# Attention units walked in plain order (context tile first, then each latent tile), with unused names dropped and semaphore declarations regrouped

A Trainium2 kernel in raw Bass, reviewed for correctness before it was run.

## The reference

~~~python
import jax, jax.numpy as jnp
from jax import lax
import numpy as np
D_MODEL = 1024
BATCH = 1
SEQ = 128
DEPTH = 1
DEC_BATCH = 1
DEC_SEQ = 512
PAST_LEN = 128
GRID_W = 64
M_HEADS = 8
M_DK = 64
M_DV = 128
M_WIDTH = M_HEADS * M_DV
CHUNK = 64
A_HEADS = 16
KV_HEADS = 4
GROUP = A_HEADS // KV_HEADS
HEAD_DIM = 64
A_WIDTH = A_HEADS * HEAD_DIM
ROPE_THETA = 10000.0
Q_BLOCK = 128
D_FF = 2816
N_MOD = 9
EPS = 1e-6
MIX_SIZES = (M_HEADS * M_DK, M_HEADS * M_DK, M_WIDTH, M_WIDTH, 4 * M_HEADS,
             A_WIDTH, KV_HEADS * HEAD_DIM, KV_HEADS * HEAD_DIM, 2 * D_MODEL)
D_PROJ = sum(MIX_SIZES)
kernel_name = "hybrid_mlstm_gqa_flow_step"
def rms_norm(x, gain):
    xf = x.astype(jnp.float32)
    y = xf * lax.rsqrt(jnp.mean(xf * xf, axis=-1, keepdims=True) + EPS)
    return (y * gain.astype(jnp.float32)).astype(x.dtype)
def swiglu(h, w_in, w_out):
    a, b = jnp.split(h @ w_in, 2, axis=-1)
    return (jax.nn.silu(a) * b) @ w_out
def axial_rope(x):
    B, T, H, hd = x.shape
    rows = T // GRID_W
    r, c = jnp.meshgrid(jnp.arange(rows), jnp.arange(GRID_W), indexing="ij")
    pos = jnp.stack([r.reshape(-1), c.reshape(-1)], axis=-1).astype(jnp.float32)
    half = hd // 2
    pairs = half // 2
    inv_freq = ROPE_THETA ** (-jnp.arange(pairs, dtype=jnp.float32) / pairs)
    ang = pos[:, :, None] * inv_freq
    cos = jnp.cos(ang)[None, :, None]
    sin = jnp.sin(ang)[None, :, None]
    xf = x.astype(jnp.float32).reshape(B, T, H, 2, half)
    x1, x2 = xf[..., :pairs], xf[..., pairs:]
    out = jnp.concatenate([x1 * cos - x2 * sin, x2 * cos + x1 * sin], axis=-1)
    return out.reshape(B, T, H, hd).astype(x.dtype)
def block_attention(q, k, v):
    B, T, H, hd = q.shape
    nb = T // Q_BLOCK
    qb = jnp.moveaxis(q.reshape(B, nb, Q_BLOCK, KV_HEADS, GROUP, hd), 1, 0)
    scale = hd ** -0.5
    def one_block(qi):
        s = jnp.einsum("bqkgd,bskd->bkgqs", qi, k).astype(jnp.float32) * scale
        p = jax.nn.softmax(s, axis=-1).astype(v.dtype)
        return jnp.einsum("bkgqs,bskd->bqkgd", p, v)
    o = lax.map(one_block, qb)
    return jnp.moveaxis(o, 0, 1).reshape(B, T, H, hd)
def mlstm_scan(q, k, v, log_f, log_i, C0, n0, m0):
    B, H, T, DK = q.shape
    DV = v.shape[-1]
    nc = T // CHUNK
    def to_chunks(a):
        return jnp.moveaxis(a.reshape(B, H, nc, CHUNK, *a.shape[3:]), 2, 0)
    xs = tuple(to_chunks(a) for a in (q, k, v, log_f, log_i))
    lower = jnp.tril(jnp.ones((CHUNK, CHUNK), dtype=bool))
    def step(carry, inp):
        C, n, m = carry
        qc, kc, vc, fc, ic = inp
        b = jnp.cumsum(fc, axis=-1)
        dmat = jnp.where(lower, b[..., :, None] - b[..., None, :] + ic[..., None, :], -jnp.inf)
        inter = b + m[..., None]
        m_t = jnp.maximum(inter, jnp.max(dmat, axis=-1))
        w_inter = jnp.exp(inter - m_t)
        s = jnp.einsum("bhtd,bhsd->bhts", qc, kc) * jnp.exp(dmat - m_t[..., None])
        num = (w_inter[..., None] * jnp.einsum("bhtd,bhde->bhte", qc, C)
               + jnp.einsum("bhts,bhse->bhte", s, vc))
        den = w_inter * jnp.einsum("bhtd,bhd->bht", qc, n) + jnp.sum(s, axis=-1)
        h = num / jnp.maximum(jnp.abs(den), jnp.exp(-m_t))[..., None]
        b_last = b[..., -1]
        g = b_last[..., None] - b + ic
        m_new = jnp.maximum(b_last + m, jnp.max(g, axis=-1))
        a_prev = jnp.exp(b_last + m - m_new)
        kw = kc * jnp.exp(g - m_new[..., None])[..., None]
        C_new = a_prev[..., None, None] * C + jnp.einsum("bhsd,bhse->bhde", kw, vc)
        n_new = a_prev[..., None] * n + jnp.sum(kw, axis=2)
        return (C_new, n_new, m_new), h
    (C, n, m), hs = lax.scan(step, (C0, n0, m0), xs)
    h = jnp.moveaxis(hs, 0, 2).reshape(B, H, T, DV)
    return h, C, n, m
def mlstm_bidir(q, k, v, gates, C0, n0, m0):
    hs, Cs, ns, ms = [], [], [], []
    for d in range(2):
        log_i = jnp.moveaxis(gates[:, :, d, 0], 1, 2)
        log_f = jax.nn.log_sigmoid(jnp.moveaxis(gates[:, :, d, 1], 1, 2))
        seq = (q, k, v, log_f, log_i)
        if d == 1:
            seq = tuple(jnp.flip(a, axis=2) for a in seq)
        h, C, n, m = mlstm_scan(*seq, C0[:, d], n0[:, d], m0[:, d])
        if d == 1:
            h = jnp.flip(h, axis=2)
        hs.append(h); Cs.append(C); ns.append(n); ms.append(m)
    return hs[0] + hs[1], jnp.stack(Cs, 1), jnp.stack(ns, 1), jnp.stack(ms, 1)
def token_mixer(h, w_in, gate_bias, m_norm, qk_norm, w_bm, w_ba, w_out, ctx):
    B, T, _ = h.shape
    f32 = jnp.float32
    idx = np.cumsum(MIX_SIZES)[:-1].tolist()
    mq, mk, mv, mo, mg, aq, ak, av, bg = jnp.split(h @ w_in, idx, axis=-1)
    mq = jnp.transpose(mq.reshape(B, T, M_HEADS, M_DK), (0, 2, 1, 3)).astype(f32) * (M_DK ** -0.5)
    mk = jnp.transpose(mk.reshape(B, T, M_HEADS, M_DK), (0, 2, 1, 3)).astype(f32)
    mv = jnp.transpose(mv.reshape(B, T, M_HEADS, M_DV), (0, 2, 1, 3)).astype(f32)
    mg = mg.reshape(B, T, 2, 2, M_HEADS).astype(f32) + gate_bias.astype(f32)
    if ctx is None:
        C0 = jnp.zeros((B, 2, M_HEADS, M_DK, M_DV), f32)
        n0 = jnp.zeros((B, 2, M_HEADS, M_DK), f32)
        m0 = jnp.zeros((B, 2, M_HEADS), f32)
    else:
        C0, n0, m0 = (a.astype(f32) for a in ctx[2:])
    hm, C, n, m = mlstm_bidir(mq, mk, mv, mg, C0, n0, m0)
    hm = rms_norm(jnp.transpose(hm, (0, 2, 1, 3)), m_norm.reshape(M_HEADS, M_DV))
    hm = (hm * jax.nn.sigmoid(mo.reshape(B, T, M_HEADS, M_DV).astype(f32))).reshape(B, T, M_WIDTH)
    aq = rms_norm(aq.reshape(B, T, A_HEADS, HEAD_DIM), qk_norm[0])
    ak = rms_norm(ak.reshape(B, T, KV_HEADS, HEAD_DIM), qk_norm[1])
    av = av.reshape(B, T, KV_HEADS, HEAD_DIM)
    if ctx is None:
        k_all, v_all = ak, av
    else:
        aq = axial_rope(aq)
        k_all = jnp.concatenate([axial_rope(ak), ctx[0].astype(ak.dtype)], axis=1)
        v_all = jnp.concatenate([av, ctx[1].astype(av.dtype)], axis=1)
    ha = block_attention(aq, k_all, v_all).reshape(B, T, A_WIDTH)
    g = jax.nn.sigmoid(bg.reshape(B, T, 2, D_MODEL))
    y = g[:, :, 0] * (hm.astype(h.dtype) @ w_bm) + g[:, :, 1] * (ha @ w_ba)
    return y @ w_out, (ak, av, C, n, m)
def trunk_layer(x, mod, n_pre, n_post, f_in, f_out, mix_w, ctx):
    sh0, sc0, g0, sh1, sc1, g1, sh2, sc2, g2 = jnp.split(mod, N_MOD, axis=-1)
    h = rms_norm(x, n_pre[0]) * (1 + sc0) + sh0
    x = x + 0.5 * g0 * rms_norm(swiglu(h, f_in[0], f_out[0]), n_post[0])
    h = rms_norm(x, n_pre[1]) * (1 + sc1) + sh1
    y, st = token_mixer(h, *mix_w, ctx)
    x = x + g1 * rms_norm(y, n_post[1])
    h = rms_norm(x, n_pre[2]) * (1 + sc2) + sh2
    x = x + 0.5 * g2 * rms_norm(swiglu(h, f_in[1], f_out[1]), n_post[2])
    return x, st
def setup_inputs(seed: int = 0) -> dict:
    key = jax.random.key(seed)
    ks = jax.random.split(key, 24)
    nrm = jax.random.normal
    f_bias_base = jnp.stack([jnp.zeros((M_HEADS,)), jnp.linspace(3.0, 6.0, M_HEADS)])
    return {
        "x_prompt": nrm(ks[0], (BATCH, SEQ, D_MODEL), jnp.float32),
        "x_sample": nrm(ks[1], (DEC_BATCH, DEC_SEQ, D_MODEL), jnp.float32),
        "c": nrm(ks[2], (DEC_BATCH, D_MODEL), jnp.float32),
        "cache_k": nrm(ks[3], (DEC_BATCH, DEPTH, PAST_LEN, KV_HEADS, HEAD_DIM), jnp.float32),
        "cache_v": nrm(ks[4], (DEC_BATCH, DEPTH, PAST_LEN, KV_HEADS, HEAD_DIM), jnp.float32),
        "state_C": 0.5 * nrm(ks[5], (DEC_BATCH, DEPTH, 2, M_HEADS, M_DK, M_DV), jnp.float32),
        "state_n": 0.5 * nrm(ks[6], (DEC_BATCH, DEPTH, 2, M_HEADS, M_DK), jnp.float32),
        "state_m": 0.5 * nrm(ks[7], (DEC_BATCH, DEPTH, 2, M_HEADS), jnp.float32),
        "c_ctx": nrm(ks[8], (D_MODEL,), jnp.float32),
        "w_mod": 0.5 * D_MODEL ** -0.5 * nrm(ks[9], (DEPTH, D_MODEL, N_MOD * D_MODEL), jnp.float32),
        "b_mod": 0.02 * nrm(ks[10], (DEPTH, N_MOD * D_MODEL), jnp.float32),
        "norm_pre": 1.0 + 0.05 * nrm(ks[11], (DEPTH, 3, D_MODEL), jnp.float32),
        "norm_post": 1.0 + 0.05 * nrm(ks[12], (DEPTH, 3, D_MODEL), jnp.float32),
        "ffn_w_in": D_MODEL ** -0.5 * nrm(ks[13], (DEPTH, 2, D_MODEL, 2 * D_FF), jnp.float32),
        "ffn_w_out": D_FF ** -0.5 * nrm(ks[14], (DEPTH, 2, D_FF, D_MODEL), jnp.float32),
        "w_in_mix": D_MODEL ** -0.5 * nrm(ks[15], (DEPTH, D_MODEL, D_PROJ), jnp.float32),
        "mlstm_gate_bias": f_bias_base + 0.1 * nrm(ks[16], (DEPTH, 2, 2, M_HEADS), jnp.float32),
        "mlstm_norm": 1.0 + 0.05 * nrm(ks[17], (DEPTH, M_WIDTH), jnp.float32),
        "qk_norm": 1.0 + 0.05 * nrm(ks[18], (DEPTH, 2, HEAD_DIM), jnp.float32),
        "w_branch_m": M_WIDTH ** -0.5 * nrm(ks[19], (DEPTH, M_WIDTH, D_MODEL), jnp.float32),
        "w_branch_a": A_WIDTH ** -0.5 * nrm(ks[20], (DEPTH, A_WIDTH, D_MODEL), jnp.float32),
        "w_out": D_MODEL ** -0.5 * nrm(ks[21], (DEPTH, D_MODEL, D_MODEL), jnp.float32),
    }
def reference(x_prompt, x_sample, c, cache_k, cache_v, state_C, state_n, state_m, c_ctx,
              w_mod, b_mod, norm_pre, norm_post, ffn_w_in, ffn_w_out, w_in_mix,
              mlstm_gate_bias, mlstm_norm, qk_norm, w_branch_m, w_branch_a, w_out):
    y_prompt = x_prompt
    y_sample = x_sample
    ks_, vs_, Cs_, ns_, ms_ = [], [], [], [], []
    for l in range(DEPTH):
        mix_w = (w_in_mix[l], mlstm_gate_bias[l], mlstm_norm[l], qk_norm[l],
                 w_branch_m[l], w_branch_a[l], w_out[l])
        mod_ctx = (jax.nn.silu(c_ctx) @ w_mod[l] + b_mod[l])[None, None, :]
        mod_lat = (jax.nn.silu(c) @ w_mod[l] + b_mod[l])[:, None, :]
        y_prompt, (k_new, v_new, C_new, n_new, m_new) = trunk_layer(
            y_prompt, mod_ctx, norm_pre[l], norm_post[l], ffn_w_in[l], ffn_w_out[l], mix_w, None)
        ks_.append(k_new); vs_.append(v_new)
        Cs_.append(C_new); ns_.append(n_new); ms_.append(m_new)
        ctx = (cache_k[:, l], cache_v[:, l], state_C[:, l], state_n[:, l], state_m[:, l])
        y_sample, _ = trunk_layer(
            y_sample, mod_lat, norm_pre[l], norm_post[l], ffn_w_in[l], ffn_w_out[l], mix_w, ctx)
    dt = x_prompt.dtype
    new_cache_k = jnp.stack(ks_, axis=1)
    new_cache_v = jnp.stack(vs_, axis=1)
    new_state_C = jnp.stack(Cs_, axis=1).astype(dt)
    new_state_n = jnp.stack(ns_, axis=1).astype(dt)
    new_state_m = jnp.stack(ms_, axis=1).astype(dt)
    return (y_prompt, y_sample, new_cache_k, new_cache_v, new_state_C, new_state_n, new_state_m)
_drawn_inputs = setup_inputs
def setup_inputs(seed=0):
    import zlib
    import numpy as np
    out = dict(_drawn_inputs(seed))
    spreads = {}
    factors = {'cache_k': 4.358,
     'cache_v': 3.71,
     'state_C': 4.986,
     'state_n': 8.0,
     'state_m': 8.0,
     'norm_post': 2.973,
     'mlstm_norm': 4.148}
    for name, (base, spread) in spreads.items():
        noise = np.random.default_rng([zlib.crc32(name.encode()), seed]).standard_normal(out[name].shape)
        drawn = base * np.exp(spread * noise) if base else spread * noise
        out[name] = __import__('jax').numpy.asarray(drawn.astype(out[name].dtype))
    for name, factor in factors.items():
        out[name] = (out[name] * factor).astype(out[name].dtype)
    return out
~~~

## The kernel before

This version passed the check below.

Parts that the change does not touch are left out, as marked.

~~~python
from contextlib import ExitStack
import numpy as np
import concourse.bass as bass
from concourse import mybir
F32 = mybir.dt.float32
F32R = mybir.dt.float32r
ALU = mybir.AluOpType
ACT = mybir.ActivationFunctionType
AX = mybir.AxisListType
P = 128
D = 1024
KC = D // P
TP, TS = 128, 512
N = TP + TS
LAG = 3
BANK_A = 2
LN_EXP = "natural_log_exp_and_others"
NT = N // P
HALF = N // 2
DFF = 2816
NJ = DFF // P
PHASES = (8, 8, 6)
PAST = 128
H, DK, DV = 8, 64, 128
AH, KVH, HD = 16, 4, 64
GRID_W = 64
EPS = 1e-6
NMOD = 9
MOD_T = 4
MOD_W = MOD_T * P
MOD_FIRST = 2 * KC // MOD_T
MOD_LATER = NMOD * KC // MOD_T - MOD_FIRST
MOD_DVE = 2
MOD_K = ((0, 3), (3, 6), (6, 8))
RAWS = 4
GROUPS = ((0, slice(0, TP)), (1, slice(TP, N)))
L_GATE, L_MQ, L_MK, L_MV, L_AV, L_AK, L_AQ, L_MO, L_BM, L_BA, L_OUT, L_END = np.cumsum(
    [0, 1, 4, 4, 8, 2, 2, 8, 8, 16, 16, 8]).tolist()
FFN_TILES = 2 * NJ + KC * len(PHASES)
T_MIX = FFN_TILES
T_FFN1 = T_MIX + L_END
T_END = T_FFN1 + FFN_TILES
ROW_M, ROW_END = 2 + 2 * NT + 4 + 7, 2 + 2 * NT + 4 + 7 + 4 + 3
QK = L_MO - L_AK
NKC = L_AQ - L_AK
UNITS = NT * 4
HEADS = NT * AH
STATES = ((0, 0), (1, 0), (0, 1), (1, 4), (0, 2), (1, 3), (0, 3), (1, 2))
C_N = 6 * P + 2 * TS
R_N = H * P + 4 * P + P
V_PRE, V_POST, V_MN, V_CC, V_QG, V_KG, V_N = 72, 96, 120, 128, 144, 145, 146
def unit(k):
    q = k // 2
    return (q % 2, q // 2) if q < AH else (q // (AH // 2), q % (AH // 2))
def latents(k):
    return sum(unit(j)[0] > 0 for j in range(k + 1))
class Tile:
    def __init__(self, c, i=0):
        self.c, self.i = c, i
        self.raw, self.slot = c % RAWS, c % 2
        self.n = 4 * i + c
        self.quad = i + c // 4
        self.pair = 2 * i + c // 2
    def plus(self, k):
        return Tile(self.c + k, self.i)
def build(nc, a):
    ctx = ExitStack()
    with ctx:
        def sem(name):
            return ctx.enter_context(nc.semaphore(name))
# ... lines 71 to 162 left out
        psum = ctx.enter_context(nc.psum_tensor("psum", [P, 8, 512], F32))
# ... lines 164 to 173 left out
        def mod_out(n, bank=7):
            return psum[:, bank, n:n + P]
        ld_small, ld_row, ld_x = sem("ld_small"), sem("ld_row"), [sem(f"ld_x{c}") for c in range(NT)]
        raw_in = [sem(f"raw_in{s}") for s in range(RAWS)]
        raw_free = sem("raw_free")
        w_hi = sem("w_hi")
        tile_done = sem("tile_done")
        ev = [sem("ev0"), sem("ev1")]
        mod0_in = [sem(f"mod0_in{s}") for s in range(MOD_FIRST)]
        mod_in = [sem(f"mod_in{s}") for s in range(3)]
        mod0_mul, mod0_ev = sem("mod0_mul"), sem("mod0_ev")
        mod_mul, mod_done, mod_ev = sem("mod_mul"), sem("mod_done"), sem("mod_ev")
        mod_ready = sem("mod_ready")
        vec_t, v_ready, silc_ready = sem("vec_t"), sem("v_ready"), sem("silc_ready")
        post_ready, y_in = sem("post_ready"), sem("y_in")
        ysq_in, sq_sum, ystat_mm = sem("ysq_in"), sem("sq_sum"), sem("ystat_mm")
        x_t, x_ev = sem("x_t"), [sem("x_ev0"), sem("x_ev1")]
        sq_in, stat_mm = sem("sq_in"), sem("stat_mm")
        rb_ln, rb_ready = sem("rb_ln"), sem("rb_ready")
        pre_t, pre_h, pre_hi, h_rdy = sem("pre_t"), sem("pre_h"), [sem("pre_hi0"), sem("pre_hi1")], sem("h_rdy")
        post_t, x_upd = sem("post_t"), sem("x_upd")
        g_hi_s, g_lo_s = sem("g_hi_s"), sem("g_lo_s")
        x_spill, x_back = sem("x_spill"), sem("x_back")
        tr_done, tr_ev = sem("tr_done"), sem("tr_ev")
        row_d, row_a, tok_t, tok_ev = sem("row_d"), sem("row_a"), sem("tok_t"), sem("tok_ev")
        st_in, kw_in, kv_done, st_upd = sem("st_in"), sem("kw_in"), sem("kv_done"), sem("st_upd")
        m_spread = sem("m_spread")
        front, e_min, e_exp, qw_in, s_in = (sem(n) for n in ("front", "e_min", "e_exp", "qw_in", "s_in"))
        nums, den_s, hm_in, ss_in, hm_sc, hm_t, hm_ev = (
            sem(n) for n in ("nums", "den_s", "hm_in", "ss_in", "hm_sc", "hm_t", "hm_ev"))
        ones_v, eps_in, dv = sem("ones_v"), sem("eps_in"), sem("dv")
        qk_st, qk_rb, qk_rs = sem("qk_st"), sem("qk_rb"), sem("qk_rs")
        rope, rope_out, rope_c, y_sum = sem("rope"), sem("rope_out"), sem("rope_c"), sem("y_sum")
        ak_sw = sem("ak_sw")
        ck_in, ck_t, ck_ev = sem("ck_in"), sem("ck_t"), sem("ck_ev")
        sc, nmx, aexp, rcp, p_nrm, atr, pta, ptb, pv, ha_ev = (sem(n) for n in (
            "sc", "nmx", "aexp", "rcp", "p_nrm", "atr", "pta", "ptb", "pv", "ha_ev"))
        mg, mg_hi, mg_lo = sem("mg"), sem("mg_hi"), sem("mg_lo")
        hah, hal, yh, yl = sem("hah"), sem("hal"), sem("yh"), sem("yl")
        ot, oe, out_st, misc_st = sem("ot"), [sem("oe0"), sem("oe1")], sem("out_st"), sem("misc_st")
        block = ctx.enter_context(nc.Block())
        @block.sync
        def _(sp):
            def load(t, src, nk=KC):
                sp.wait_ge(raw_free, t.n + 1)
                sp.dma_start(raw[t.raw][:, 0:nk, :].rearrange("p k c -> p (k c)"), src).then_inc(raw_in[t.raw], 16)
            def load_mod(n, part):
                lo, hi = MOD_K[part]
                if not (isinstance(n, int) and n == 0):
# ... lines 223 to 300 left out
            sp.dma_start(a["o_m"].rearrange("a b d h -> h (a b d)"), mout[:, :],
                         allow_slow_non_contiguous=True).then_inc(misc_st, 16)
            sp.wait_ge(st_upd, 2)
            for d in range(2):
                sp.dma_start(a["o_C"][0, 0, d].rearrange("(j g) k v -> (g k) j v", g=2),
                             cp[:, d, :, 0:DV]).then_inc(misc_st, 16)
                sp.dma_start(a["o_n"][0, 0, d].rearrange("(j g) (k o) -> (g k) j o", g=2, o=1),
                             cp[:, d, :, DV:DV + 1], allow_slow_non_contiguous=True).then_inc(misc_st, 16)
            sp.wait_ge(hm_ev, UNITS)
            sp.wait_ge(misc_st, 16 * 5)
            for r in range(2):
                sp.dma_start(ck2[:, :, r, :], a["cache_k"].rearrange("s (g d) -> s g d", g=KVH)).then_inc(ck_in, 16)
            sp.dma_start(av[:, NT, :], a["cache_v"]).then_inc(ck_in, 16)
            mix(L_AV + 2, L_AQ + 6)
            sp.wait_ge(rope_out, NKC)
            for hh in range(2):
                sp.dma_start(ak[hh * HD:(hh + 1) * HD, NKC:2 * NKC, :], ak[(1 - hh) * HD:(2 - hh) * HD, 0:NKC, :]).then_inc(ak_sw, 16)
            mix(L_AQ + 6, L_MO + 2)
            sp.wait_ge(ck_ev, 2)
            sp.dma_start(a["o_k"], ko[:, :]).then_inc(misc_st, 16)
            sp.wait_ge(tr_ev, 14)
            sp.dma_start(a["o_v"], av[:, 0, :]).then_inc(misc_st, 16)
            sp.wait_ge(misc_st, 16 * 7)
            sp.wait_ge(x_spill, 16)
            sp.dma_start(x[:, :, :].rearrange("p k n -> p (k n)"), a["x_keep"]).then_inc(x_back, 16)
            mix(L_MO + 2, L_END)
            ffn(1, T_FFN1)
            for c in range(NT):
                sp.wait_ge(oe[c % 2], c // 2 + 1)
                dst = a["o_yp"][0] if c == 0 else a["o_ys"][0, (c - 1) * P:c * P]
                sp.dma_start(dst, otok[c][:, :]).then_inc(out_st, 16)
            sp.wait_ge(out_st, 16 * NT)
        @block.tensor
        def _(pe):
# ... lines 335 to 383 left out
            def stats_y(n):
                for part, src in enumerate((rb, sq[(KC - 1) % 2])):
                    if part == 0:
                        pe.wait_ge(sq_sum, (KC - 2) * (n + 1))
                    else:
                        pe.wait_ge(ysq_in, KC * (n + 1))
                    for h in range(2):
                        last = mm(half_out(2, h), ones_d, src[:, h * HALF:(h + 1) * HALF],
                                  start=(part == 0), stop=(part == 1))
                last.then_inc(ystat_mm, 1)
            def stats(n):
                for k in range(KC):
# ... lines 396 to 496 left out
            def spread_m(n):
# ... lines 498 to 504 left out
                for hh in range(2):
                    last = mm(bc[:, :, hh, :], sel1[:, 2 * j + hh, :], nm[:, :, tok], start=True, stop=True)
                last.then_inc(m_spread, 1)
            def front_of(n):
                c, j = n // 4, n % 4
                tok = slice(c * P, (c + 1) * P)
                if n >= 1:
                    pe.wait_ge(s_in, n)
                if c > 0:
                    mm(psum[:, 5, P:3 * P].rearrange("p (d t) -> p d t", d=2), sel2[:, j, :], t1[:, :, tok],
                       start=True, stop=True)
                for hh in range(2):
                    half = slice(hh * DK, (hh + 1) * DK)
                    last = mm(psum[:, 5 + hh, 0:P], mk[half, j, tok], mq[half, j, tok], start=True, stop=True)
                last.then_inc(front, 1)
            def nums_of(n):
                c, j = n // 4, n % 4
                pe.wait_ge(s_in, n + 1)
                if n >= 2:
                    pe.wait_ge(hm_in, n - 1)
# ... lines 525 to 555 left out
            def qk_stats(n):
                t = Tile(T_MIX + L_AK + n)
                pe.wait_ge(ev[t.slot], t.pair + 1)
                if n >= 1:
                    pe.wait_ge(qk_rb, n)
                    pe.wait_ge(rope, n)
                for h in range(2):
                    mm(half_out(2, h), ones_h, sq[n % 2][:, h * HALF:(h + 1) * HALF], start=True, stop=True)
                mm(psum[:, 6, :], swap, qk(n)[:, TP:N], start=True, stop=True).then_inc(qk_st, 1)
            for l in range(L_AV, L_MO):
# ... lines 566 to 575 left out
                if l == L_AQ + 3:
                    pe.wait_ge(rope_out, NKC)
                    pe.wait_ge(ck_ev, 1)
                    for n in range(NKC):
                        last = tp(psum[:, 7, n * P:(n + 1) * P], ak[:, n, 0:P], ident)
                    last.then_inc(ck_t, 1)
                if l > L_AK:
                    qk_stats(l - 1 - L_AK)
            qk_stats(QK - 1)
            def scores(k):
                c, m, s = *unit(k), k % 2
                half = slice(s * HD, (s + 1) * HD)
                if k >= 2:
                    pe.wait_ge(aexp, k - 1)
                else:
                    pe.wait_ge(ck_ev, 2)
                    pe.wait_ge(ak_sw, 32)
                    pe.wait_ge(rope_out, QK)
                q = aq[half, m, c * P:(c + 1) * P]
                g = m // 2
                key = g // 2 + (0 if g % 2 == s else NKC)
                if c == 0:
                    last = mm(psum[:, 4 * s, 0:P], q, ak[half, key, 0:TP], start=True, stop=True)
                else:
                    mm(psum[:, 4 * s, :], q, ak[half, key, TP:N], start=True, stop=True)
                    last = mm(psum[:, 4 * s + 1, 0:PAST], q, akc[half, m // 2, :], start=True, stop=True)
                last.then_inc(sc, 1)
            def turn_p(k):
                c, s = unit(k)[0], k % 2
                pe.wait_ge(p_nrm, k + 1)
                if k >= 2:
                    pe.wait_ge(ha_ev, k - 1)
                for b in range(1 if c == 0 else NT):
                    bank, o = (4 * s + 2, b) if b < BANK_A else (4 * s + 3, b - BANK_A)
                    last = tp(psum[:, bank, o * P:(o + 1) * P], sa[s][:, b * P:(b + 1) * P], ident)
                last.then_inc(atr, 1)
            def values(k):
                c, m, s = *unit(k), k % 2
                pe.wait_ge(pta, k + 1)
                if c > 0:
                    pe.wait_ge(ptb, latents(k))
                tiles = [0] if c == 0 else list(range(1, NT + 1))
                for b, v in enumerate(tiles):
                    last = mm(psum[s * HD:(s + 1) * HD, 4 * s + 3, 3 * P:4 * P],
                              av[:, v, (m // 2) * HD:(m // 2 + 1) * HD], sb[s][:, b * P:(b + 1) * P],
                              start=(b == 0), stop=(b == len(tiles) - 1))
                last.then_inc(pv, 1)
            scores(0)
            scores(1)
            for k in range(HEADS):
# ... lines 626 to 647 left out
            for k in range(KC):
                pe.wait_ge(x_upd, 2 * KC + k + 1)
                for c in range(NT - 1):
                    last = tp(flat(c)[:, k * P:(k + 1) * P], x[:, k, c * P:(c + 1) * P], ident)
            last.then_inc(ot, 1)
            pe.wait_ge(oe[0], 1)
            for k in range(KC):
                last = tp(flat(0)[:, k * P:(k + 1) * P], x[:, k, (NT - 1) * P:N], ident)
            last.then_inc(ot, 1)
        @block.scalar
        def _(act):
# ... lines 659 to 665 left out
            def inv_root(n):
                fn(halves(rb[:, :]), both(2), ACT.Ln, bias=epsc[:, 0:1]).then_inc(rb_ln, 1)
                act.wait_ge(rb_ln, n + 1)
                fn(rb[:, :], rb[:, :], ACT.Exp, scale=-0.5).then_inc(rb_ready, 1)
            def stats(n, ready):
                for k in range(KC):
                    ready(k)
                    if k >= 2:
                        act.wait_ge(stat_mm, 8 * n + k - 1)
                    fn(sq[k % 2][:, :], x[:, k, :], ACT.Square).then_inc(sq_in, 1)
                act.wait_ge(stat_mm, 8 * n + KC)
                inv_root(2 * n)
            def square_y(l, m, t):
                act.wait_ge(ev[t.slot], t.pair + 1)
                if m >= 2:
                    act.wait_ge(sq_sum, (KC - 2) * l + max(m - 2, 1))
                else:
                    act.wait_ge(stat_mm, KC * (l + 1))
                fn(sq[m % 2][:, :], y[:, m, :], ACT.Square).then_inc(ysq_in, 1)
                act.wait_ge(ysq_in, KC * l + m + 1)
                for g, cols in GROUPS:
                    last = fn(y[:, m, cols], y[:, m, cols], ACT.Copy, scale=post_s[:, l, m, g:g + 1])
                last.then_inc(y_in, 1)
            def root_y(l):
                act.wait_ge(ystat_mm, l + 1)
                inv_root(2 * l + 1)
            def normed(l):
                for k in range(KC):
                    act.wait_ge(pre_t, 8 * l + k + 1)
                    if k >= 2:
                        act.wait_ge(h_rdy, 8 * l + k - 1)
                    for g, cols in GROUPS:
                        last = fn(sb[k % 2][:, cols], sa[k % 2][:, cols], ACT.Identity,
# ... lines 699 to 715 left out
            def ffn(f, base):
                j0 = 0
                for p, nj in enumerate(PHASES):
                    with act.Fori(0, nj // 2) as i:
                        for u in range(4):
                            t = Tile(base + u, i)
                            s = t.c // 2 % 2
                            if u % 2 == 0:
                                done(t)
                                fn(halves(sa[s][:, :]), both(t.slot), ACT.Silu).then_inc(ev[t.slot], 1)
                                split(t.plus(2))
                            else:
# ... lines 728 to 738 left out
                    if p == len(PHASES) - 1:
                        act.preload_act_table_set(LN_EXP)
                        act.wait_ge(post_ready, 2 * f + 1)
                        for u in range(KC):
                            if u == KC - 1:
# ... lines 744 to 758 left out
            stats(1, lambda k: act.wait_ge(x_upd, k + 1))
            act.wait_ge(mod_ready, 2)
            normed(1)
            for l in range(L_AV):
# ... lines 763 to 780 left out
                if l == L_GATE:
                    act.wait_ge(row_d, 1)
                    fn(t1[:, :, :], t1[:, :, :], ACT.Exp, scale=-1.0).then_inc(row_a, 1)
                    act.wait_ge(row_a, 1)
                    fn(t1[:, :, :], t1[:, :, :], ACT.Ln, bias=epsc[0:H, 1:2]).then_inc(row_a, 1)
                if l == L_MK - 1:
                    act.wait_ge(row_d, ROW_END)
                    fn(ar[:, :, :], ar[:, :, :], ACT.Exp).then_inc(row_a, 1)
                    fn(t1[:, :, :], t1[:, :, :], ACT.Exp).then_inc(row_a, 1)
                    fn(gf[:, :, :], gf[:, :, :], ACT.Exp).then_inc(row_a, 1)
                    fn(gm[:, :, :], gm[:, :, :], ACT.Exp, scale=-1.0).then_inc(row_a, 1)
            def squares(n):
                act.wait_ge(hm_in, n + 1)
                for hh in range(2):
                    last = fn(sq[1][:, (2 * (n % 2) + hh) * P:(2 * (n % 2) + hh + 1) * P], hmt[:, n % 2, hh, :], ACT.Square, accum_out=ss[:, n % 2, hh:hh + 1])
                last.then_inc(ss_in, 1)
                act.wait_ge(ss_in, 3 * n + 1)
                fn(ss[:, n % 2, :], ss[:, n % 2, :], ACT.Ln, bias=epsc[:, 0:1], scale=1.0 / DV).then_inc(ss_in, 1)
                act.wait_ge(ss_in, 3 * n + 2)
                fn(ss[:, n % 2, :], ss[:, n % 2, :], ACT.Exp, scale=-0.5).then_inc(ss_in, 1)
            def store_hm(n):
                c, j = n // 4, n % 4
                act.wait_ge(hm_t, n + 1)
                for hh in range(2):
# ... lines 805 to 808 left out
            for n in range(UNITS):
                act.wait_ge(e_min, n + 1)
                fn(sa[n % 2][:, 0:4 * P], sa[n % 2][:, 0:4 * P], ACT.Exp).then_inc(e_exp, 1)
                if n >= 3:
                    store_hm(n - 3)
# ... lines 814 to 818 left out
            def inv_rms(e):
                act.wait_ge(qk_st, e + 1)
                if e >= 1:
                    act.wait_ge(rope_out, e)
                fn(halves(rb[:, :]), both(2), ACT.Ln, bias=epsc[:, 0:1]).then_inc(qk_rb, 1)
                act.wait_ge(qk_rb, e + 1)
                fn(rb[:, :], rb[:, :], ACT.Exp, scale=-0.5).then_inc(qk_rs, 1)
            for l in range(L_AV, L_MO):
                t = Tile(T_MIX + l)
# ... lines 828 to 834 left out
                    if n >= 2:
                        act.wait_ge(qk_st, n - 1)
                    last = fn(halves(sq[n % 2][:, :]), both(t.slot), ACT.Square)
                last.then_inc(ev[t.slot], 1)
                split(t.plus(2))
                if l > L_AK:
                    inv_rms(l - 1 - L_AK)
            inv_rms(QK - 1)
            def take_p(k):
                c, s = unit(k)[0], k % 2
                act.wait_ge(atr, k + 1)
                if k >= 2:
                    act.wait_ge(pv, k - 1)
                w = P if c == 0 else BANK_A * P
                copy(sb[s][:, 0:w], psum[:, 4 * s + 2, 0:w]).then_inc(pta, 1)
            def store_ha(k):
                c, m, s = *unit(k), k % 2
                half = slice(s * HD, (s + 1) * HD)
                act.wait_ge(pv, k + 1)
                copy(ha[half, m, c * P:(c + 1) * P], psum[half, 4 * s + 3, 3 * P:4 * P]).then_inc(ha_ev, 1)
            def exponentials(k):
                c, s = unit(k)[0], k % 2
                act.wait_ge(nmx, 2 * k + 2)
                if k >= 2:
                    act.wait_ge(atr, k - 1)
                w = P if c == 0 else N
                fn(sa[s][:, 0:w], flat(2 * s)[:, 0:w], ACT.Exp, bias=amax[:, s:s + 1], scale=HD ** -0.5,
                   accum_out=asum[:, s:s + 1]).then_inc(aexp, 1)
            exponentials(0)
            exponentials(1)
            for k in range(HEADS):
# ... lines 866 to 874 left out
            for l in range(L_MO, L_END):
                t = Tile(T_MIX + l)
                done(t)
                if l < L_BM:
                    m = l - L_MO
                    if m >= 2:
                        act.wait_ge(mg, m - 1)
                    fn(halves(sa[m % 2][:, :]), both(t.slot), ACT.Sigmoid).then_inc(ev[t.slot], 1)
                elif l < L_OUT:
                    m, gate = (l - L_BM) % 16 // 2, (l - L_BM) % 2 == 0
                    if gate:
                        if m >= 2:
                            v = t.plus(-3)
                            act.wait_ge(ev[v.slot], v.pair + 1)
                        fn(halves(sa[m % 2][:, :]), both(t.slot), ACT.Sigmoid).then_inc(ev[t.slot], 1)
                else:
                    m = l - L_OUT
# ... lines 892 to 896 left out
                if L_OUT <= l < L_END - 1:
                    act.wait_ge(post_ready, 2)
                    square_y(1, m, t)
                if L_MO < l <= L_BM:
# ... lines 901 to 916 left out
            for c in range(0, NT, 2):
                act.wait_ge(ot, c // (NT - 1) + 1)
                copy(otok[c][:, :], flat(c % (NT - 1))).then_inc(oe[0], 1)
        @block.vector
        def _(dve):
            tt, ts, stt, copy = dve.tensor_tensor, dve.tensor_scalar, dve.scalar_tensor_tensor, dve.tensor_copy
            steps = [0]
            def step(ins):
                steps[0] += 1
                ins.then_inc(dv, 1)
                dve.wait_ge(dv, steps[0])
            def split(t):
                dve.wait_ge(w_hi, t.n + 1)
                tt(wlo[t.slot][:, :, :], raw[t.raw][:, :, :], whi[t.slot][:, :, :].bitcast(F32),
                   ALU.subtract).then_inc(raw_free, 1)
            def done(t):
                dve.wait_ge(tile_done, t.n + 3)
            def inverse(n):
                dve.wait_ge(rb_ready, n + 1)
            def normed(l):
                def low(k):
                    if k % 2:
                        dve.wait_ge(pre_h, 8 * l + k + 1)
                        copy(h_hi[:, k, :], sb[k % 2][:, :]).then_inc(pre_hi[1], 1)
                    dve.wait_ge(pre_hi[k % 2], 4 * l + k // 2 + 1)
                    tt(h_lo[:, k, :], sb[k % 2][:, :], h_hi[:, k, :].bitcast(F32), ALU.subtract).then_inc(h_rdy, 1)
                for k in range(KC):
                    if k >= 2:
                        dve.wait_ge(pre_h, 8 * l + k - 1)
                    tt(sa[k % 2][:, :], x[:, k, :], rb[:, :], ALU.mult).then_inc(pre_t, 1)
                    if k >= 1:
                        low(k - 1)
                low(KC - 1)
            def add_square(l, m):
                dve.wait_ge(ysq_in, KC * l + m + 1)
                if m == 1:
                    tt(rb[:, :], sq[0][:, :], sq[1][:, :], ALU.add).then_inc(sq_sum, 1)
                elif m >= 2:
                    dve.wait_ge(sq_sum, (KC - 2) * l + m - 1)
                    tt(rb[:, :], rb[:, :], sq[m % 2][:, :], ALU.add).then_inc(sq_sum, 1)
            def residual(l):
                def add(k):
                    dve.wait_ge(post_t, 8 * l + k + 1)
                    tt(x[:, k, :], x[:, k, :], sa[k % 2][:, :], ALU.add).then_inc(x_upd, 1)
                for k in range(KC):
                    if k >= 2:
                        dve.wait_ge(x_upd, 8 * l + k - 1)
                    dve.wait_ge(y_in, KC * l + k + 1)
                    tt(sa[k % 2][:, :], y[:, k, :], rb[:, :], ALU.mult).then_inc(post_t, 1)
                    if k >= 1:
# ... lines 967 to 970 left out
            def scales(l, which):
# ... lines 972 to 974 left out
                else:
                    stt(post_s[:, l, :, :], mod[:, (3 * l + 2) * KC:(3 * l + 3) * KC, :], 0.5 if l != 1 else 1.0,
                        per_group(V_POST + l * KC), ALU.mult, ALU.mult).then_inc(post_ready, 1)
            def over_k(w, ks, done_mul, before):
                for k in ks:
# ... lines 980 to 997 left out
            dve.sem_inc(raw_free, RAWS)
            dve.memset(epsc[:, 0:1], EPS).then_inc(eps_in, 1)
            dve.memset(epsc[:, 1:2], 1.0).then_inc(eps_in, 1)
            dve.wait_ge(vec_t, 1)
            copy(vT[:, :], psum[:, 6, 0:V_N]).then_inc(v_ready, 1)
            for k in range(1, KC, 2):
                dve.wait_ge(x_t, k + 1)
                copy(x[:, k, :], flat(1)[:, 0:N]).then_inc(x_ev[1], 1)
            dve.wait_ge(v_ready, 1)
            dve.wait_ge(silc_ready, 1)
            dve.wait_ge(mod0_in[MOD_DVE], 16)
            over_k(mw0[MOD_DVE], range(KC), mod0_mul, 0)
            split(Tile(0))
            split(Tile(1))
            dve.wait_ge(mod_done, 1)
            first = 2 * KC
            tt(mod[:, 0:first, :], mod_out(0)[:, 0:2 * first].rearrange("p (t g) -> p t g", g=2),
               vT[:, 0:first].rearrange("p (t o) -> p t o", o=1).broadcast_to([P, first, 2]), ALU.add).then_inc(mod0_ev, 1)
            dve.wait_ge(mod0_ev, 1)
            take_sums(MOD_DVE * MOD_T, 6)
            dve.wait_ge(mod_ev, 1)
            stt(pre_s[:, 0, :, :], mod[:, KC:2 * KC, :], 1.0, per_group(V_PRE), ALU.add, ALU.mult).then_inc(mod_ready, 1)
            inverse(0)
            dve.wait_ge(x_ev[0], 4)
            dve.wait_ge(x_ev[1], 4)
            normed(0)
            def ffn(f, base):
                it = j0 = 0
                for p, nj in enumerate(PHASES):
                    with dve.Fori(0, nj // 2) as i:
                        for u in range(4):
                            t = Tile(base + u, i)
# ... lines 1030 to 1087 left out
                    base += KC
                    j0 += nj
            ffn(0, 0)
            dve.wait_ge(mod_ev, MOD_LATER + 1)
            scales(1, "post")
            scales(2, "post")
            scales(1, "pre")
            stt(pre_s[:, 2, :, :], mod[:, 7 * KC:8 * KC, :], 1.0, per_group(V_PRE + 2 * KC),
                ALU.add, ALU.mult).then_inc(mod_ready, 1)
            inverse(1)
            residual(0)
            inverse(2)
            dve.wait_ge(x_upd, KC)
            normed(1)
            def take_turned(jb):
                dve.wait_ge(tr_done, jb + 1)
                if jb < 4:
                    dst = mkt[:, :, jb * P:(jb + 1) * P]
                elif jb < 12:
                    dst = vt[:, :, jb - 4, 0:DV]
                else:
# ... lines 1109 to 1160 left out
            for l in range(L_AV):
                split(Tile(T_MIX + l + 2))
                if l == 0:
                    dve.wait_ge(tile_done, 2 + T_MIX)
                    dve.memset(vt[:, :, :, DV:DV + 1], 1.0).then_inc(ones_v, 1)
                    forget()
                if l == 1:
# ... lines 1168 to 1199 left out
            def decays(n):
# ... lines 1201 to 1205 left out
                for d in range(2):
                    for hh in range(2):
                        o = (2 * d + hh) * P
                        last = stt(e[:, d, hh, :], psum[:, 4, o:o + P], tk[:, 0, c, d, 2 * j + hh:2 * j + hh + 1],
                                   mask[d], ALU.add, ALU.min)
                last.then_inc(e_min, 1)
                dve.wait_ge(front, n + 1)
                if c > 0:
                    q = mq[:, j, c * P:(c + 1) * P].rearrange("p (o t) -> p o t", o=1).broadcast_to([P, 2, P])
                    tt(qw[:, n % 2, :, :], q, psum[:, 5, P:3 * P].rearrange("p (d t) -> p d t", d=2), ALU.mult)
                if n >= 2:
                    scale_hm(n - 2)
                dve.wait_ge(e_exp, n + 1)
                for hh in range(2):
                    s = psum[:, 5 + hh, 0:P].rearrange("p (o t) -> p o t", o=1).broadcast_to([P, 2, P])
                    last = tt(e[:, :, hh, :], e[:, :, hh, :], s, ALU.mult)
                last.then_inc(s_in, 1)
            def outputs(n):
                c, j, s = n // 4, n % 4, n % 2
# ... lines 1225 to 1240 left out
                if n >= 2:
                    dve.wait_ge(hm_t, n - 1)
                tt(hmt[:, s, :, :], tmp[:, :, 0, :], tmp[:, :, 1, :], ALU.add).then_inc(hm_in, 1)
            def scale_hm(n):
                dve.wait_ge(ss_in, 3 * n + 3)
                r = ss[:, n % 2, :].rearrange("p (g o) -> p g o", o=1).broadcast_to([P, 2, DV])
                tt(hmt[:, n % 2, :, :], hmt[:, n % 2, :, :], r, ALU.mult).then_inc(hm_sc, 1)
            dve.wait_ge(kv_done, len(STATES))
            dve.wait_ge(st_upd, len(STATES))
# ... lines 1250 to 1256 left out
            def turn_halves(e):
                dst = qk(e)
                lat = dst[:, TP:N]
                dve.wait_ge(qk_st, e + 1)
                tt(sb[0][:, 0:TS], psum[:, 6, :], sin, ALU.mult).then_inc(rope, 1)
                tt(lat, lat, cos, ALU.mult).then_inc(rope_c, 1)
                dve.wait_ge(rope_c, 2 * e + 1)
                tt(lat, lat, sb[0][:, 0:TS], ALU.add).then_inc(rope_c, 1)
                dve.wait_ge(rope_c, 2 * e + 2)
                dve.wait_ge(qk_rs, e + 1)
                tt(dst, dst, rb[:, :], ALU.mult).then_inc(rope_out, 1)
            for l in range(L_AV, L_MO):
                split(Tile(T_MIX + l + 2))
# ... lines 1270 to 1272 left out
                    dve.wait_ge(ck_t, 1)
                    copy(akc[:, :, :].rearrange("p g s -> p (g s)"), psum[:, 7, :]).then_inc(ck_ev, 1)
                if l == L_AQ + 3:
                    dve.wait_ge(ck_t, 2)
                    copy(ko[:, :], psum[:, 7, 0:KVH * HD]).then_inc(ck_ev, 1)
                if l > L_AK:
                    turn_halves(l - 1 - L_AK)
            turn_halves(QK - 1)
            def top(k):
                c, s = unit(k)[0], k % 2
                w = P if c == 0 else N
                dve.wait_ge(sc, k + 1)
                dve.reduce_max(amax[:, s:s + 1], flat(2 * s)[:, 0:w], AX.X).then_inc(nmx, 1)
                dve.wait_ge(nmx, 2 * k + 1)
                ts(amax[:, s:s + 1], amax[:, s:s + 1], -HD ** -0.5, None, ALU.mult).then_inc(nmx, 1)
            def divide(k):
                c, s = unit(k)[0], k % 2
                w = P if c == 0 else N
                dve.wait_ge(aexp, k + 1)
                dve.reciprocal(arec[:, s:s + 1], asum[:, s:s + 1]).then_inc(rcp, 1)
                dve.wait_ge(rcp, k + 1)
                ts(sa[s][:, 0:w], sa[s][:, 0:w], arec[:, s:s + 1], None, ALU.mult).then_inc(p_nrm, 1)
            def take_last(k):
                s = k % 2
                dve.wait_ge(atr, k + 1)
                dve.wait_ge(pv, k - 1)
                copy(sb[s][:, BANK_A * P:N], psum[:, 4 * s + 3, 0:N - BANK_A * P]).then_inc(ptb, 1)
            top(0)
            top(1)
            for k in range(HEADS):
                if k >= 1 and unit(k - 1)[0] > 0:
                    take_last(k - 1)
                divide(k)
                if k + 2 < HEADS:
                    top(k + 2)
            take_last(HEADS - 1)
            def low_m(m):
                dve.wait_ge(mg_hi, m + 1)
                tt(m_lo[:, m, :], sb[m % 2][:, :], m_hi[:, m, :].bitcast(F32), ALU.subtract).then_inc(mg_lo, 1)
            for l in range(L_MO, L_END):
# ... lines 1313 to 1324 left out
                elif l < L_OUT:
# ... lines 1326 to 1333 left out
                    else:
                        done(t)
                        if m >= 2:
                            dve.wait_ge(y_sum, m - 1)
                        else:
                            dve.wait_ge(mg_lo, KC)
                        tt(halves(sb[m % 2][:, :]), halves(sa[m % 2][:, :]), both(t.slot), ALU.mult).then_inc(ev[t.slot], 1)
                        dve.wait_ge(ev[t.slot], t.pair + 1)
                        tt(y[:, m, :], y[:, m, :], sb[m % 2][:, :], ALU.add).then_inc(y_sum, 1)
                if l == L_BA - 1:
                    for k in range(KC):
                        dve.wait_ge(hah, k + 1)
                        tt(m_lo[:, k, :], ha[:, k, :], m_hi[:, k, :].bitcast(F32), ALU.subtract).then_inc(hal, 1)
                if l in (L_OUT - 2, L_OUT - 1):
                    for k in range(KC - 1) if l == L_OUT - 2 else (KC - 1,):
                        dve.wait_ge(yh, k + 1)
                        tt(h_lo[:, k, :], y[:, k, :], h_hi[:, k, :].bitcast(F32), ALU.subtract).then_inc(yl, 1)
                if L_OUT < l < L_END - 1:
                    add_square(1, l - 1 - L_OUT)
            inverse(3)
            dve.wait_ge(x_back, 16)
            residual(1)
            inverse(4)
            dve.wait_ge(x_upd, 2 * KC)
            normed(2)
            ffn(1, T_FFN1)
            inverse(5)
            residual(2)
            for c in range(1, NT, 2):
                dve.wait_ge(ot, 1)
                copy(otok[c][:, :], flat(c)).then_inc(oe[1], 1)
def constants():
    c = np.zeros((P, C_N), np.float32)
    r = np.arange(P)
    c[:, 0:P] = np.eye(P)
    c[:, P:2 * P] = 1.0 / D
# ... lines 1370 to 1390 left out
def lay_out(i):
# ... lines 1392 to 1400 left out
    gates = np.tile(mg.reshape(D, 4, 1, H), (1, 1, 4, 1)).reshape(D, P)
# ... lines 1402 to 1422 left out
OUTS = (("o_yp", (1, TP, D)), ("o_ys", (1, TS, D)), ("o_k", (PAST, KVH * HD)), ("o_v", (PAST, KVH * HD)),
        ("o_C", (1, 1, 2, H, DK, DV)), ("o_n", (1, 1, 2, H, DK)), ("o_m", (1, 1, 2, H)))
def kernel(**inputs):
# ... lines 1426 to 1429 left out
    for name, v in lay_out(inputs).items():
        v = np.ascontiguousarray(v)
        arrays[f"in_{name}"] = v
        a[name] = nc.dram_tensor(f"in_{name}", v.shape, mybir.dt.from_np(v.dtype), kind="ExternalInput").ap()
    for name, shape in OUTS:
        a[name] = nc.dram_tensor(name, shape, F32, kind="ExternalOutput").ap()
    a["x_keep"] = nc.dram_tensor("x_keep", (P, KC * N), F32, kind="Internal").ap()
# ... lines 1437 to 1443 left out
~~~

## The change

The attention phase drops the helper that interleaved context and latent units. It takes the 80 units in straight order instead, with query tile `k // AH` and head pair `k % AH // 2`, so the 16 context units come first. The count of second-half evacuations then becomes the closed form `k + 1 - AH`, and the vector engine starts `take_last` once `k - 1 >= AH`. The rest is tidying: `T_END` and `qw_in` go, `inverse` becomes `root_ready`, semaphores are regrouped by phase, and two long lines are wrapped.

~~~diff
--- before.py
+++ after.py
@@ -38,9 +38,8 @@
     [0, 1, 4, 4, 8, 2, 2, 8, 8, 16, 16, 8]).tolist()
 FFN_TILES = 2 * NJ + KC * len(PHASES)
 T_MIX = FFN_TILES
 T_FFN1 = T_MIX + L_END
-T_END = T_FFN1 + FFN_TILES
 ROW_M, ROW_END = 2 + 2 * NT + 4 + 7, 2 + 2 * NT + 4 + 7 + 4 + 3
 QK = L_MO - L_AK
 NKC = L_AQ - L_AK
 UNITS = NT * 4
@@ -48,13 +47,8 @@
 STATES = ((0, 0), (1, 0), (0, 1), (1, 4), (0, 2), (1, 3), (0, 3), (1, 2))
 C_N = 6 * P + 2 * TS
 R_N = H * P + 4 * P + P
 V_PRE, V_POST, V_MN, V_CC, V_QG, V_KG, V_N = 72, 96, 120, 128, 144, 145, 146
-def unit(k):
-    q = k // 2
-    return (q % 2, q // 2) if q < AH else (q // (AH // 2), q % (AH // 2))
-def latents(k):
-    return sum(unit(j)[0] > 0 for j in range(k + 1))
 class Tile:
     def __init__(self, c, i=0):
         self.c, self.i = c, i
         self.raw, self.slot = c % RAWS, c % 2
@@ -179,39 +173,39 @@
         w_hi = sem("w_hi")
         tile_done = sem("tile_done")
         ev = [sem("ev0"), sem("ev1")]
         mod0_in = [sem(f"mod0_in{s}") for s in range(MOD_FIRST)]
+        mod0_mul, mod0_ev = sem("mod0_mul"), sem("mod0_ev")
         mod_in = [sem(f"mod_in{s}") for s in range(3)]
-        mod0_mul, mod0_ev = sem("mod0_mul"), sem("mod0_ev")
         mod_mul, mod_done, mod_ev = sem("mod_mul"), sem("mod_done"), sem("mod_ev")
-        mod_ready = sem("mod_ready")
-        vec_t, v_ready, silc_ready = sem("vec_t"), sem("v_ready"), sem("silc_ready")
-        post_ready, y_in = sem("post_ready"), sem("y_in")
-        ysq_in, sq_sum, ystat_mm = sem("ysq_in"), sem("sq_sum"), sem("ystat_mm")
-        x_t, x_ev = sem("x_t"), [sem("x_ev0"), sem("x_ev1")]
+        mod_ready, post_ready = sem("mod_ready"), sem("post_ready")
+        vec_t, v_ready, silc_ready, eps_in = sem("vec_t"), sem("v_ready"), sem("silc_ready"), sem("eps_in")
+        x_t, x_ev, dv = sem("x_t"), [sem("x_ev0"), sem("x_ev1")], sem("dv")
         sq_in, stat_mm = sem("sq_in"), sem("stat_mm")
+        ysq_in, sq_sum, ystat_mm, y_in = sem("ysq_in"), sem("sq_sum"), sem("ystat_mm"), sem("y_in")
         rb_ln, rb_ready = sem("rb_ln"), sem("rb_ready")
-        pre_t, pre_h, pre_hi, h_rdy = sem("pre_t"), sem("pre_h"), [sem("pre_hi0"), sem("pre_hi1")], sem("h_rdy")
+        pre_t, pre_h, h_rdy = sem("pre_t"), sem("pre_h"), sem("h_rdy")
+        pre_hi = [sem("pre_hi0"), sem("pre_hi1")]
         post_t, x_upd = sem("post_t"), sem("x_upd")
         g_hi_s, g_lo_s = sem("g_hi_s"), sem("g_lo_s")
         x_spill, x_back = sem("x_spill"), sem("x_back")
         tr_done, tr_ev = sem("tr_done"), sem("tr_ev")
         row_d, row_a, tok_t, tok_ev = sem("row_d"), sem("row_a"), sem("tok_t"), sem("tok_ev")
         st_in, kw_in, kv_done, st_upd = sem("st_in"), sem("kw_in"), sem("kv_done"), sem("st_upd")
-        m_spread = sem("m_spread")
-        front, e_min, e_exp, qw_in, s_in = (sem(n) for n in ("front", "e_min", "e_exp", "qw_in", "s_in"))
+        ones_v = sem("ones_v")
+        m_spread, front, e_min, e_exp, s_in = (sem(n) for n in ("m_spread", "front", "e_min", "e_exp", "s_in"))
         nums, den_s, hm_in, ss_in, hm_sc, hm_t, hm_ev = (
             sem(n) for n in ("nums", "den_s", "hm_in", "ss_in", "hm_sc", "hm_t", "hm_ev"))
-        ones_v, eps_in, dv = sem("ones_v"), sem("eps_in"), sem("dv")
         qk_st, qk_rb, qk_rs = sem("qk_st"), sem("qk_rb"), sem("qk_rs")
-        rope, rope_out, rope_c, y_sum = sem("rope"), sem("rope_out"), sem("rope_c"), sem("y_sum")
-        ak_sw = sem("ak_sw")
+        rope, rope_c, rope_out, ak_sw = sem("rope"), sem("rope_c"), sem("rope_out"), sem("ak_sw")
         ck_in, ck_t, ck_ev = sem("ck_in"), sem("ck_t"), sem("ck_ev")
         sc, nmx, aexp, rcp, p_nrm, atr, pta, ptb, pv, ha_ev = (sem(n) for n in (
             "sc", "nmx", "aexp", "rcp", "p_nrm", "atr", "pta", "ptb", "pv", "ha_ev"))
         mg, mg_hi, mg_lo = sem("mg"), sem("mg_hi"), sem("mg_lo")
         hah, hal, yh, yl = sem("hah"), sem("hal"), sem("yh"), sem("yl")
-        ot, oe, out_st, misc_st = sem("ot"), [sem("oe0"), sem("oe1")], sem("out_st"), sem("misc_st")
+        y_sum = sem("y_sum")
+        ot, oe = sem("ot"), [sem("oe0"), sem("oe1")]
+        out_st, misc_st = sem("out_st"), sem("misc_st")
         block = ctx.enter_context(nc.Block())
         @block.sync
         def _(sp):
             def load(t, src, nk=KC):
@@ -313,9 +307,10 @@
             sp.dma_start(av[:, NT, :], a["cache_v"]).then_inc(ck_in, 16)
             mix(L_AV + 2, L_AQ + 6)
             sp.wait_ge(rope_out, NKC)
             for hh in range(2):
-                sp.dma_start(ak[hh * HD:(hh + 1) * HD, NKC:2 * NKC, :], ak[(1 - hh) * HD:(2 - hh) * HD, 0:NKC, :]).then_inc(ak_sw, 16)
+                sp.dma_start(ak[hh * HD:(hh + 1) * HD, NKC:2 * NKC, :],
+                             ak[(1 - hh) * HD:(2 - hh) * HD, 0:NKC, :]).then_inc(ak_sw, 16)
             mix(L_AQ + 6, L_MO + 2)
             sp.wait_ge(ck_ev, 2)
             sp.dma_start(a["o_k"], ko[:, :]).then_inc(misc_st, 16)
             sp.wait_ge(tr_ev, 14)
@@ -582,9 +577,9 @@
                 if l > L_AK:
                     qk_stats(l - 1 - L_AK)
             qk_stats(QK - 1)
             def scores(k):
-                c, m, s = *unit(k), k % 2
+                c, m, s = k // AH, k % AH // 2, k % 2
                 half = slice(s * HD, (s + 1) * HD)
                 if k >= 2:
                     pe.wait_ge(aexp, k - 1)
                 else:
@@ -600,21 +595,21 @@
                     mm(psum[:, 4 * s, :], q, ak[half, key, TP:N], start=True, stop=True)
                     last = mm(psum[:, 4 * s + 1, 0:PAST], q, akc[half, m // 2, :], start=True, stop=True)
                 last.then_inc(sc, 1)
             def turn_p(k):
-                c, s = unit(k)[0], k % 2
+                c, s = k // AH, k % 2
                 pe.wait_ge(p_nrm, k + 1)
                 if k >= 2:
                     pe.wait_ge(ha_ev, k - 1)
                 for b in range(1 if c == 0 else NT):
                     bank, o = (4 * s + 2, b) if b < BANK_A else (4 * s + 3, b - BANK_A)
                     last = tp(psum[:, bank, o * P:(o + 1) * P], sa[s][:, b * P:(b + 1) * P], ident)
                 last.then_inc(atr, 1)
             def values(k):
-                c, m, s = *unit(k), k % 2
+                c, m, s = k // AH, k % AH // 2, k % 2
                 pe.wait_ge(pta, k + 1)
                 if c > 0:
-                    pe.wait_ge(ptb, latents(k))
+                    pe.wait_ge(ptb, k + 1 - AH)
                 tiles = [0] if c == 0 else list(range(1, NT + 1))
                 for b, v in enumerate(tiles):
                     last = mm(psum[s * HD:(s + 1) * HD, 4 * s + 3, 3 * P:4 * P],
                               av[:, v, (m // 2) * HD:(m // 2 + 1) * HD], sb[s][:, b * P:(b + 1) * P],
@@ -791,9 +786,10 @@
                     fn(gm[:, :, :], gm[:, :, :], ACT.Exp, scale=-1.0).then_inc(row_a, 1)
             def squares(n):
                 act.wait_ge(hm_in, n + 1)
                 for hh in range(2):
-                    last = fn(sq[1][:, (2 * (n % 2) + hh) * P:(2 * (n % 2) + hh + 1) * P], hmt[:, n % 2, hh, :], ACT.Square, accum_out=ss[:, n % 2, hh:hh + 1])
+                    o = (2 * (n % 2) + hh) * P
+                    last = fn(sq[1][:, o:o + P], hmt[:, n % 2, hh, :], ACT.Square, accum_out=ss[:, n % 2, hh:hh + 1])
                 last.then_inc(ss_in, 1)
                 act.wait_ge(ss_in, 3 * n + 1)
                 fn(ss[:, n % 2, :], ss[:, n % 2, :], ACT.Ln, bias=epsc[:, 0:1], scale=1.0 / DV).then_inc(ss_in, 1)
                 act.wait_ge(ss_in, 3 * n + 2)
@@ -840,21 +836,21 @@
                 if l > L_AK:
                     inv_rms(l - 1 - L_AK)
             inv_rms(QK - 1)
             def take_p(k):
-                c, s = unit(k)[0], k % 2
+                c, s = k // AH, k % 2
                 act.wait_ge(atr, k + 1)
                 if k >= 2:
                     act.wait_ge(pv, k - 1)
                 w = P if c == 0 else BANK_A * P
                 copy(sb[s][:, 0:w], psum[:, 4 * s + 2, 0:w]).then_inc(pta, 1)
             def store_ha(k):
-                c, m, s = *unit(k), k % 2
+                c, m, s = k // AH, k % AH // 2, k % 2
                 half = slice(s * HD, (s + 1) * HD)
                 act.wait_ge(pv, k + 1)
                 copy(ha[half, m, c * P:(c + 1) * P], psum[half, 4 * s + 3, 3 * P:4 * P]).then_inc(ha_ev, 1)
             def exponentials(k):
-                c, s = unit(k)[0], k % 2
+                c, s = k // AH, k % 2
                 act.wait_ge(nmx, 2 * k + 2)
                 if k >= 2:
                     act.wait_ge(atr, k - 1)
                 w = P if c == 0 else N
@@ -930,9 +926,9 @@
                 tt(wlo[t.slot][:, :, :], raw[t.raw][:, :, :], whi[t.slot][:, :, :].bitcast(F32),
                    ALU.subtract).then_inc(raw_free, 1)
             def done(t):
                 dve.wait_ge(tile_done, t.n + 3)
-            def inverse(n):
+            def root_ready(n):
                 dve.wait_ge(rb_ready, n + 1)
             def normed(l):
                 def low(k):
                     if k % 2:
@@ -1016,9 +1012,9 @@
             dve.wait_ge(mod0_ev, 1)
             take_sums(MOD_DVE * MOD_T, 6)
             dve.wait_ge(mod_ev, 1)
             stt(pre_s[:, 0, :, :], mod[:, KC:2 * KC, :], 1.0, per_group(V_PRE), ALU.add, ALU.mult).then_inc(mod_ready, 1)
-            inverse(0)
+            root_ready(0)
             dve.wait_ge(x_ev[0], 4)
             dve.wait_ge(x_ev[1], 4)
             normed(0)
             def ffn(f, base):
@@ -1093,11 +1089,11 @@
             scales(2, "post")
             scales(1, "pre")
             stt(pre_s[:, 2, :, :], mod[:, 7 * KC:8 * KC, :], 1.0, per_group(V_PRE + 2 * KC),
                 ALU.add, ALU.mult).then_inc(mod_ready, 1)
-            inverse(1)
+            root_ready(1)
             residual(0)
-            inverse(2)
+            root_ready(2)
             dve.wait_ge(x_upd, KC)
             normed(1)
             def take_turned(jb):
                 dve.wait_ge(tr_done, jb + 1)
@@ -1278,16 +1274,16 @@
                 if l > L_AK:
                     turn_halves(l - 1 - L_AK)
             turn_halves(QK - 1)
             def top(k):
-                c, s = unit(k)[0], k % 2
+                c, s = k // AH, k % 2
                 w = P if c == 0 else N
                 dve.wait_ge(sc, k + 1)
                 dve.reduce_max(amax[:, s:s + 1], flat(2 * s)[:, 0:w], AX.X).then_inc(nmx, 1)
                 dve.wait_ge(nmx, 2 * k + 1)
                 ts(amax[:, s:s + 1], amax[:, s:s + 1], -HD ** -0.5, None, ALU.mult).then_inc(nmx, 1)
             def divide(k):
-                c, s = unit(k)[0], k % 2
+                c, s = k // AH, k % 2
                 w = P if c == 0 else N
                 dve.wait_ge(aexp, k + 1)
                 dve.reciprocal(arec[:, s:s + 1], asum[:, s:s + 1]).then_inc(rcp, 1)
                 dve.wait_ge(rcp, k + 1)
@@ -1299,9 +1295,9 @@
                 copy(sb[s][:, BANK_A * P:N], psum[:, 4 * s + 3, 0:N - BANK_A * P]).then_inc(ptb, 1)
             top(0)
             top(1)
             for k in range(HEADS):
-                if k >= 1 and unit(k - 1)[0] > 0:
+                if k - 1 >= AH:
                     take_last(k - 1)
                 divide(k)
                 if k + 2 < HEADS:
                     top(k + 2)
@@ -1349,16 +1345,16 @@
                         dve.wait_ge(yh, k + 1)
                         tt(h_lo[:, k, :], y[:, k, :], h_hi[:, k, :].bitcast(F32), ALU.subtract).then_inc(yl, 1)
                 if L_OUT < l < L_END - 1:
                     add_square(1, l - 1 - L_OUT)
-            inverse(3)
+            root_ready(3)
             dve.wait_ge(x_back, 16)
             residual(1)
-            inverse(4)
+            root_ready(4)
             dve.wait_ge(x_upd, 2 * KC)
             normed(2)
             ffn(1, T_FFN1)
-            inverse(5)
+            root_ready(5)
             residual(2)
             for c in range(1, NT, 2):
                 dve.wait_ge(ot, 1)
                 copy(otok[c][:, :], flat(c)).then_inc(oe[1], 1)
~~~

## The check

The check is the build for the chip, then a run in the instruction-level simulator with its race detector on. The run must end, and the outputs must be finite and agree with the reference within bounds. The ways it can end:

A. it passes
B. a data race: two accesses to the same memory (SBUF, PSUM or DRAM) that nothing orders, a PSUM bank conflict among them
C. a semaphore race: a wait that different increments can meet, or an increment or clear that is not ordered with a wait and can change what the wait sees
D. deadlock or hang: instructions wait on each other for ever, whether the build finds the cycle, the simulator stops, or the run times out
E. NaN or inf turns up in an output or on the way
F. wrong values: finite, but they differ from the reference by more than the check allows
G. a read of memory that was never written or still holds another tile's data, or an access out of bounds
H. the build refuses the kernel: no space, an operand or instruction that the hardware rules do not allow, or a check of the builder such as low-precision accumulation
I. the chip stops the program with an error

## The review, before the run

The only behavioural change is the order of attention units. The rest is renaming and regrouping.

**Index mapping.** `HEADS` is 80 and `AH` is 16, so `k // AH` covers 0..4 and `k % AH // 2` parses as `(k % AH) // 2`, covering 0..7. With `s = k % 2`, every (tile, pair, half) occurs once, so `ha` is filled completely. For k >= 32 the old and new formulas agree. All seven functions that unpacked `unit` use the same new formula.

**`ptb` counts.** `take_last` first runs in trip k = 17, for unit 16, and raises `ptb` to 1. `values(16)` waits for `k + 1 - AH` = 1. The loop covers units 16..78 and the trailing call covers 79, giving 64 increments. `values(79)` waits for 64.

**Runs of context units.** The old order had at most two in a row; now there are sixteen, with no `ptb` handshake. Each buffer therefore needs its own ordering:
- `sa[s]`: `exponentials(k)` waits `atr >= k - 1`, so `turn_p(k-2)` has read it. That transpose waited on `p_nrm`, so the in-place divide is finished.
- `asum` and `arec`: the same chain through `rcp`, `p_nrm` and `atr` covers both.
- `amax`: `top(k)` waits `sc`. `scores(k)` waits `aexp >= k - 1`, so `exponentials(k-2)` has used the old bias.
- Score banks 4s and 4s+1: the same `aexp` wait covers the ACT read. The DVE maximum precedes it through `nmx`.
- Bank 4s+2: `turn_p(k)` waits `ha_ev >= k - 1`. `store_ha(k-2)` follows `pv`, which follows `pta`, so `take_p(k-2)` is done.
- Bank 4s+3: `values(k)` follows `pta`, hence `turn_p(k)`, hence `store_ha(k-2)`. DVE does not touch this bank in a context unit.
- `sb[s]`: `take_p(k)` waits `pv >= k - 1`, so `values(k-2)` has finished reading.

**Change to latent at unit 16.** `turn_p(16)` writes banks 2 and 3 after `ha_ev >= 15`. `take_last(16)` waits `atr >= 17` and `pv >= 15`, so `values(14)` no longer reads `sb[0]`. Two blocks in bank 2 and three in bank 3 make the five key tiles. The output uses columns 3P:4P, beside the 3P that `take_last` reads. The DVE read and the later PE write of bank 3 are ordered by `ptb`, so they cannot collide.

**Deadlock.** The latent pattern already ran over tiles 2, 3 and 4 with the same trip structure. A context unit only removes waits, so it adds no cycle. `take_last(k-1)` needs `turn_p(k-1)` and `values(k-3)`, neither of which depends on it.

**First and last use.** Units 0 and 1 were context before and still carry the `ck_ev`, `ak_sw` and `rope_out` waits. The first latent unit moves from 2 to 16, so its reads of `akc` and of the cached `av` tile only come later. The last 48 units are unchanged, so the handover to the `L_MO` tiles is too.

**Written bits and numerics.** Each `values` group is issued without a break on PE, and its first matmul has `start=True`. No other write enters that bank in the middle of the group. Sums inside each unit are unchanged.

**Names.** Every old semaphore reappears except `qw_in`. The `qw` multiply shown carries no increment, and `nums_of` waits on `s_in`, a later DVE instruction. All six `inverse` calls became `root_ready`. The new `o` in `squares` gives the same slices.

**Least trusted place.** Parts of the code are left out, and a leftover use of `T_END`, `unit`, `latents` or `qw_in` there would stop the build. Nothing shown uses any of them. The loop bodies for PE and ACT are also partly hidden, but they drive the same functions by k.

Chances: A 93%, B 1.5%, C 0.5%, D 1.5%, E 0.3%, F 0.7%, G 0.5%, H 1.8%, I 0.2%.

Forecast: A

## The result

The version passed the check.

## Why

The change has one behavioural part, the order of the 80 attention units. The rest is names, line breaks and the order of semaphore declarations. The version passed, and so did the one before it.

**Same set of units.** `c, m, s = k // AH, k % AH // 2, k % 2` gives each of the 5 tiles, 8 pairs and 2 halves once for k = 0..79. From k = 32 on it equals the old `unit(k)`. Before that, the old order alternated two context and two latent units, while the new one runs 16 context units and then tile 1. All eight functions that called `unit` use the new formula, so the three engines agree on which unit k is. One left on the old formula, had `unit` been kept, would have used another tile or width for units such as k = 2.

**`ptb` counts.** `if k - 1 >= AH:` first calls `take_last(16)`, in trip k = 17. The loop makes 63 calls (units 16..78) and `take_last(HEADS - 1)` makes the 64th. `pe.wait_ge(ptb, k + 1 - AH)` asks for 1 at unit 16 and 64 at unit 79.
- Leaving out `- AH` would ask for 17 before `values(16)`, while at most `take_last(16)` and `take_last(17)` could have run, since `take_last(18)` waits for `pv` at 17, which `values(16)` itself raises. The wait could not be met.
- Writing `k - AH` would let `values(16)` start with `ptb` at 0. Its matmuls could then read `sb[0]` from column `BANK_A * P` while DVE still fills it, and could write bank 3 while DVE reads it.
- A test of `k >= AH` would have called `take_last(15)` for a context unit. It would copy columns that unit never produced and put the count one ahead.

**A run of context units without `ptb`.** With no DVE evacuation, reuse rests on other waits, each two units back because `s = k % 2`.
- Bank 4s+3: `values(k)` waits `pta >= k + 1`. That copy follows `turn_p(k)`, which waited `ha_ev >= k - 1`, so `store_ha(k-2)` has read the bank. Without the `ha_ev` wait, no wait printed here would keep PE from overwriting a result that ACT has not copied; whether the order of the omitted ACT loop body would still do so cannot be read from the page.
- `sb[s]`: `take_p(k)` has `act.wait_ge(pv, k - 1)`, so `values(k-2)` has finished.
- `sa[s]`: `exponentials(k)` has `act.wait_ge(atr, k - 1)`, so `turn_p(k-2)` has read it.
- Score banks and `amax`: `scores(k)` has `pe.wait_ge(aexp, k - 1)`, and `top(k)` waits on `sc`.

These waits count units of any kind, so a change of order cannot shift them. `ptb` is the one counter here that counts latent units only, and it is the one whose waited values had to change.

**The switch at unit 16.** `turn_p(16)` waits `ha_ev >= 15`, so `store_ha(14)` is done before the transposes write bank 3. `take_last(16)` then waits `atr >= 17` and `pv >= 15`.

**Entry and names.** Units 0 and 1 are context in both orders and carry the `ck_ev`, `ak_sw` and `rope_out` waits. PE runs in order, so the later units inherit them. `qw_in` is the only semaphore dropped, and no line printed uses it. The build went through, so the omitted lines do not hold a stale name that the build would evaluate.

**Not settled.** The bodies of the main PE and ACT attention loops are omitted, so their exact interleaving rests on the run. Whether the new order is faster or slower is not run. Each slip described above is reasoned from the code and not run.

## On a chip

A chip run is not shown. The PSUM page of the Trainium skill says that two engines meeting in one bank and quadrant raise an error and can return wrong data, so on the chip the `ha_ev`, `ptb`, `pv` and `aexp` waits must hold under real timing. The code orders those accesses by semaphores on the instructions themselves, and the simulator pass agrees with that, but timing on silicon remains unmeasured.

## The review in hindsight

The forecast was right. The deciding step was to separate `ptb`, which counts only latent units, from the counters that advance once per unit. The review set the 64 increments against the first wait of 1 and the last wait of 64. It then followed each two-deep buffer through a run of context units, the case the old order never held for more than two units, and closed each with a printed wait.

One argument was loose. "A context unit only removes waits, so it adds no cycle" does not by itself prove a reordering free of deadlock, because a new order also moves the transitions between unit kinds. Here there is a single context-to-latent transition, at unit 16, the review worked that one out with numbers, and the run ended, so the conclusion stood. The review also counted seven functions that unpacked `unit`; the diff shows eight, all changed alike. It also named the omitted lines as the place of least trust, and the passing build closed the worry about stale names there.

## What to carry to other kernels

When the order of work items changes, sort the semaphores into those that every item raises by the same amount and the rest. The first kind keeps its formulas where they count positions in the order. The second needs its increments and waits recounted at the first item, the last item and each change of kind. Then check the longest new run of one kind: every buffer and PSUM bank that compute instructions reuse in it, matmuls that follow each other on PE apart (but not two from different row tiles of one tiling mode into one bank and quadrant), must be ordered by a wait or an explicit drain that this run itself executes, directly or through other engines. When several engines decode the same index, check that all of them changed together.
